# A change to a kernel

A Trainium2 kernel in Tile for eight cores. Each change is traced through the code before it is run; then its result is given, and at the end why.

## The inputs

From the reference program:

~~~python
D_MODEL = 1024
BATCH = 1
SEQ = 256
DEPTH = 2
CHUNK = 64
N_EVEN = (DEPTH + 1) // 2
N_ODD = DEPTH // 2
EPS = 1e-6
ADA_SCALE = 0.5
MIX_WIDTH = D_MODEL
POOL_WIDTH = MIX_WIDTH // 2
POOL_WINDOWS = (2, 4, 8, 16)
N_POOL = len(POOL_WINDOWS)
POOL_GROUP = POOL_WIDTH // N_POOL
S5_WIDTH = MIX_WIDTH - POOL_WIDTH
S5_GROUP = 16
S5_GROUPS = S5_WIDTH // S5_GROUP
S5_STATE = 64
S5_DT_MIN = 1e-3
S5_DT_MAX = 1e-1
M2_INNER = 2 * D_MODEL
M2_HEADDIM = 64
M2_HEADS = M2_INNER // M2_HEADDIM
M2_GROUPS = 8
M2_HPG = M2_HEADS // M2_GROUPS
M2_STATE = 128
M2_CONV = 4
M2_BC = M2_GROUPS * M2_STATE
M2_CONV_DIM = M2_INNER + 2 * M2_BC
M2_PROJ = M2_INNER + M2_CONV_DIM + M2_HEADS
M2_DT_MIN = 1e-3
M2_DT_MAX = 1e-1
FFN_HIDDEN = 2816
N_EXPERTS = 8
TOP_K = 2
EXPERT_HIDDEN = 3584
kernel_name = "hybrid_pool_s5_ssd_moe_streaming_trunk"
~~~

## The kernel

This version passes the check below. Parts that the changes do not touch are left out, as marked.

~~~python
import contextlib
import math
import ml_dtypes
import numpy as np
import concourse.bass as bass
from concourse import mybir
from concourse.kernels.custom_comms.mesh import (
    tile_mesh_allgather_device,
    tile_mesh_alltoall_device,
)
F32 = mybir.dt.float32
BF16 = mybir.dt.bfloat16
I32 = mybir.dt.int32
U32 = mybir.dt.uint32
AF = mybir.ActivationFunctionType
OP = mybir.AluOpType
AX = mybir.AxisListType
PSUM = bass.MemoryType.PSUM
RG = [list(range(8))]
P = 128
T = 256
D = 1024
ND = 8
EPS = 1e-6
CAP = 128
MAGIC = 12582912.0
def input_shard_spec():
    A = ("core_a", "core_b", "hbm")
# ... lines 29 to 85 left out
def kernel(tc, ins, outs):
# ... lines 87 to 89 left out
    V, S, G, PE, Q = nc.vector, nc.scalar, nc.gpsimd, nc.tensor, nc.sync
# ... lines 91 to 98 left out
    with (
        tc.tile_pool(name="const", bufs=1) as cp,
        tc.tile_pool(name="slots", bufs=17) as sp,
        tc.tile_pool(name="big", bufs=4) as bp,
        tc.tile_pool(name="psum", bufs=8, space=PSUM) as pp,
        contextlib.ExitStack() as stack,
        contextlib.ExitStack() as stack_m,
    ):
        uid = [0]
        def nm(s):
            uid[0] += 1
            return f"{s}_{uid[0]}"
        def ps(shape, dt=F32):
            n = nm("ps")
            return pp.tile(shape, dt, name=n, tag="ps")
        def slot(shape, dt=BF16):
            n = nm("slot")
            return sp.tile(shape, dt, name=n, tag="slot")
        def big(shape, dt=BF16):
            n = nm("big")
            return bp.tile(shape, dt, name=n, tag="big")
        cur = [None]
        def phase(name):
            stack.close()
            cur[0] = stack.enter_context(tc.tile_pool(name=name, bufs=1))
        def keep(shape, dt, name):
            return cp.tile(shape, dt, name=name, tag=name)
        def cst(shape, dt, name):
            return cur[0].tile(shape, dt, name=name, tag=name)
        def wk(shape, dt, tag, bufs=2):
            return cur[0].tile(shape, dt, name=nm(tag), tag=tag, bufs=bufs)
        def uk(shape, dt, tag, bufs=1):
            return cp.tile(shape, dt, name=nm(tag), tag=tag, bufs=bufs)
        phase("ph0")
        evac_i = [0]
        act_last = [None]
        def evac(out, in_):
            evac_i[0] += 1
            if evac_i[0] % 2:
                return V.tensor_copy(out=out, in_=in_)
            act_last[0] = S.copy(out=out, in_=in_)
            return act_last[0]
        def in_order(inst, before):
            tc.add_manual_dep(
                inst.ins,
                before.ins.name,
                mybir.DependencyInfo(mybir.DependencyClass.NoSync, mybir.DependencyReason.DATA),
                reason="engine_order",
            )
        def table(func, before):
            t = S.preload_act_table(func)
            in_order(t, before)
            return t
        todo = []
        def later(nbytes, fn):
            todo.append((nbytes, fn))
        def gated(inst, gate):
            if gate is not None:
                tc.add_manual_dep(
                    inst.ins,
                    gate.ins.name,
                    mybir.DependencyInfo(mybir.DependencyClass.Sync, mybir.DependencyReason.DATA),
                    reason="load_gate",
                )
        def release(gate, budget):
            left = budget * 1e6
            while todo and left > 0:
                n, fn = todo.pop(0)
                left -= n
                gated(fn(), gate)
# ... lines 169 to 173 left out
        S.dma_start(out=ca[:], in_=ca_d[:, :])
        S.dma_start(out=lam[:, 0, :], in_=ins["s5_lam_re"][0].rearrange("(k g) p -> k (g p)", k=2))
        S.dma_start(out=lam[:, 1, :], in_=ins["s5_lam_im"][0].rearrange("(k g) p -> k (g p)", k=2))
# ... lines 177 to 184 left out
        ident, iota, trow = ca[:, 0:128], ca[:, 128:256], ca[:, 128:384]
# ... lines 186 to 226 left out
        ustrict, causal = cb[:, 0:128], cb[:, 128:256]
        w_r = keep([P, ND, 8], BF16, "w_r")
        soon(lambda: G.dma_start(out=w_r[:], in_=ins["moe_w_router"][0].rearrange("(d p) e -> p d e", p=P)))
        b_r = keep([P, 8], BF16, "b_r")
        soon(lambda: G.dma_start(out=b_r[:], in_=ins["moe_b_router"][0:1, :].to_broadcast([P, 8])))
        eid = keep([P, 1], F32, "eid")
# ... lines 233 to 240 left out
        for hf in range(2):
# ... lines 242 to 251 left out
        for wt, key in ((w_fg, "ffn_w_gate"), (w_fu, "ffn_w_up")):
# ... lines 253 to 258 left out
        for i, wt in enumerate((ada_a1, ada_b1)):
            later(7.5e5, lambda i=i, wt=wt: Q.dma_start(out=wt[:], in_=ins["ada_w"][1, :, i * 3072 : (i + 1) * 3072]))
        wm = ins["m2_w_in"][0].rearrange("(d p) c -> p d c", p=P)
        w_ma = slot([P, ND, 512])
        w_mb = slot([P, ND, 264])
        for wt, o, off, mul, n in ((w_mb, 256, 6144, 4, 4), (w_ma, 256, 2048, 256, 256), (w_mb, 0, 4096, 128, 128), (w_mb, 128, 5120, 128, 128), (w_ma, 0, 0, 256, 256)):
            later(n * 2048, lambda wt=wt, o=o, off=off, mul=mul, n=n: Q.dma_start(out=wt[:, :, o : o + n], in_=wm[:, :, bass.ds(pid * mul + off, n)]))
        w_mo = slot([P, 2, D])
# ... lines 267 to 271 left out
        def expert_loads(put, store):
            for q in range(7):
                for key, v in (("g", wg_v), ("u", wu_v)):
                    def go(hf, key=key, v=v, q=q):
                        if hf == 0:
                            store[key].append(slot([P, ND, 512]))
                        return Q.dma_start(out=store[key][q][:, hf * 4 : hf * 4 + 4, :], in_=v[:, hf * 4 : hf * 4 + 4, q * 512 : (q + 1) * 512])
                    put(5e5, lambda go=go: go(0))
                    put(5e5, lambda go=go: go(1))
            for q in range(7):
                def god(hf, q=q):
                    if hf == 0:
                        store["d"].append(slot([P, 4, D]))
                    return Q.dma_start(out=store["d"][q][:, hf * 2 : hf * 2 + 2, :], in_=wd_v[:, q * 4 + hf * 2 : q * 4 + hf * 2 + 2, :])
# ... lines 286 to 310 left out
        def warm(n):
            o = ps([P, 512])
            for _ in range(n):
                PE.matmul(o[:, 0:384], lhsT=ident, rhs=ca[:, 0:384], start=True, stop=True)
        def transpose(out, in_, idn):
            PE.transpose(out, in_, idn)
# ... lines 317 to 319 left out
        def mod_mul(blocks):
            mp = ps([P, 512])
            for j, w in enumerate(blocks):
                PE.matmul(mp[:, j : j + 1], lhsT=w, rhs=cT[:], start=True, stop=True)
            return mp
        def mod_send(tag, mp, n):
            mine = keep([P, n], F32, "mm" + tag)
            g = V.tensor_copy(out=mine[:], in_=mp[:, 0:n])
            every = keep([P, 8, n], F32, "me" + tag)
            gates.append(g)
            tile_mesh_allgather_device(tc, every[:], mine[:], "R p f -> S p R f", replica_groups=RG)
            return every
        def blocks_of(t, n):
            return [t[:, j * 128 : (j + 1) * 128] for j in range(n)]
        def mod_recv(every, l, lo, n):
            m = mod[l][:, lo : lo + n]
            V.tensor_reduce(out=m, in_=every[:].rearrange("p r f -> p f r"), op=OP.add, axis=AX.X)
            V.tensor_add(out=m, in0=m, in1=adab[:, l, lo : lo + n])
        def norm_scale(l, i):
            V.scalar_tensor_tensor(out=gain[l][:, 2 * i, :], in0=mod[l][:, 8 + 24 * i : 16 + 24 * i], scalar=1.0, in1=ng[:, l, 2 * i, :], op0=OP.add, op1=OP.mult)
        def branch_gate(l, i):
            V.tensor_mul(out=gain[l][:, 2 * i + 1, :], in0=mod[l][:, 16 + 24 * i : 24 + 24 * i], in1=ng[:, l, 2 * i + 1, :])
        manual = tc.manual_schedule(engines={mybir.EngineType.DVE, mybir.EngineType.Activation, mybir.EngineType.PE, mybir.EngineType.Pool})
        stack_m.enter_context(manual)
        MUL, ADD, SUB = OP.mult, OP.add, OP.subtract
        TWO_PI = 6.283185
# ... lines 346 to 353 left out
        V.tensor_scalar(out=cth[:, 1:2], in0=cth[:, 0:1], scalar1=0.5, scalar2=0.5, op0=MUL, op1=ADD)
        V.tensor_mul(out=cT[:], in0=cth[:, 1:2], in1=cps[:, 0:1])
# ... lines 356 to 362 left out
        V.tensor_scalar(out=lr, in0=lp_[:, 0:2], scalar1=-1e-4, scalar2=None, op0=OP.min)
        V.tensor_copy(out=li, in_=lp_[:, 2:4])
        V.scalar_tensor_tensor(out=xn[:, 1, :], in0=x_tok[:, 1, :], scalar=1.0, in1=x_tok[:, 1, :], op0=MUL, op1=MUL, accum_out=ss[:, 1:2])
        mine_a = keep([P, 16], F32, "mma")
        V.tensor_copy(out=mine_a[:], in_=mpa[:, 0:16])
# ... lines 368 to 375 left out
        def interleave(*gens):
            live = list(gens)
            while live:
                for g in list(live):
                    try:
                        next(g)
                    except StopIteration:
                        live.remove(g)
        def newton(box):
            yield from rsqrt_steps(ss[:], [P, 2], 1.0 / D, "rs0", box)
# ... lines 386 to 407 left out
        S.activation(sn, phi, AF.Sin, scale=TWO_PI)
        S.activation(cs_, aph, AF.Sin, scale=-TWO_PI, bias=epsc[:, 1:2])
# ... lines 410 to 418 left out
        V.tensor_copy(out=par[:], in_=pt[:, 0:164])
# ... lines 420 to 434 left out
        def bk(ap):
            return ap.unsqueeze(2).to_broadcast([P, 2, 16])
        def table_steps():
            for k in range(2):
                V.tensor_scalar(out=ang[:, k * T : (k + 1) * T], in0=trow, scalar1=phi[:, k : k + 1], scalar2=None, op0=MUL)
                yield
            V.tensor_scalar(out=rnd, in0=ang, scalar1=MAGIC, scalar2=MAGIC, op0=ADD, op1=SUB)
            yield
            V.tensor_sub(out=ang, in0=ang, in1=rnd)
            S.activation(sinT, ang, AF.Sin, scale=TWO_PI)
            yield
            V.scalar_tensor_tensor(out=aab, in0=ang, scalar=-1.0, in1=ang, op0=MUL, op1=OP.max)
            S.activation(cosT, aab, AF.Sin, scale=-TWO_PI, bias=epsc[:, 1:2])
            yield
        def factor_steps():
# ... lines 450 to 475 left out
            for ri in range(2):
                for k in range(2):
                    V.tensor_tensor(
                        out=bbd[:, 2 * ri + k, :].rearrange("p (g h) -> p g h", g=4),
                        in0=bb[:, 4 + ri, k, :].unsqueeze(1).to_broadcast([P, 4, 16]),
                        in1=bmask[:, k, :].unsqueeze(2).to_broadcast([P, 4, 16]),
                        op=MUL,
                    )
            yield
        h0T = big([P, ND, T])
        def h0_steps():
            mod_recv(ev_a, 0, 0, 16)
# ... lines 488 to 490 left out
            for q in range(2):
                for dd in range(4):
                    d = 4 * q + dd
                    if q:
                        S.activation(h0T[:, d, :], hpzs[q][:, dd, :], AF.Identity, bias=m0[:, d : d + 1], scale=g0[:, 0, d : d + 1])
                    else:
                        V.tensor_scalar(out=h0T[:, d, :], in0=hpzs[q][:, dd, :], scalar1=g0[:, 0, d : d + 1], scalar2=m0[:, d : d + 1], op0=MUL, op1=ADD)
                        yield
        m0, g0 = mod[0], gain[0]
        tb_, fs_, hs_ = table_steps(), factor_steps(), h0_steps()
        for _ in range(2):
# ... lines 502 to 507 left out
        for i in range(2):
            for k in range(2):
                V.tensor_tensor(
                    out=cbd[:, i, k, :].rearrange("c (g p) -> c g p", g=2),
                    in0=sc[:, i, :].unsqueeze(1).to_broadcast([64, 2, 64]),
                    in1=cmask[:, k, :].unsqueeze(2).to_broadcast([64, 2, 64]),
                    op=MUL,
                )
# ... lines 516 to 520 left out
        for i in range(4):
            transpose(btp[:, i * 128 : (i + 1) * 128], bbd[:, i, :], ident)
        next(tb_)
        bT = cst([64, 4, P], BF16, "bT")
        V.tensor_copy(out=bT[:].rearrange("p a b -> p (a b)"), in_=btp[:])
        u5b = cst([64, T], BF16, "u5b")
        V.tensor_copy(out=u5b[:], in_=up[:, 0:T])
        u5s = cst([64, T], F32, "u5s")
        S.copy(out=u5s[:], in_=up[:, 0:T])
        bu = slot([P, 2, 512])
        for ri in range(2):
            b_ = ps([P, 512])
            for k in range(2):
                PE.matmul(b_[:, k * T : (k + 1) * T], lhsT=bT[:, 2 * ri + k, :], rhs=u5b[:], start=True, stop=True)
            (S.copy if ri else V.tensor_copy)(out=bu[:, ri, :], in_=b_[:])
        utp = ps([P, 512])
        for i in range(2):
            for d in range(ND):
                PE.matmul(utp[:, i * 128 : (i + 1) * 128], lhsT=h0T[:, d, i * 128 : (i + 1) * 128], rhs=w_in[:, d, 64:192], start=d == 0, stop=d == ND - 1)
        ut = cst([P, 2, P], BF16, "ut")
        act_last[0] = S.copy(out=ut[:].rearrange("p i c -> p (i c)"), in_=utp[:, 0:256])
        table(AF.Gelu_apprx_tanh, act_last[0])
        pop = ps([P, 512])
        for i in range(2):
# ... lines 545 to 551 left out
        def scan(z, w):
            for k in range(2):
                V.tensor_tensor_scan(
                    out=z[:, k * T : (k + 1) * T],
                    data0=mag[:, k : k + 1].to_broadcast([P, T]),
                    data1=w[:, k * T : (k + 1) * T],
                    initial=0.0,
                    op0=MUL,
                    op1=ADD,
                )
        V.tensor_mul(out=a0, in0=bur, in1=cosT)
        V.tensor_mul(out=a3, in0=bur, in1=sinT)
        V.tensor_mul(out=a1, in0=bui, in1=sinT)
        V.tensor_mul(out=a2, in0=bui, in1=cosT)
        V.tensor_add(out=wr, in0=a0, in1=a1)
        V.tensor_sub(out=wi_, in0=a2, in1=a3)
        scan(zr, wr)
        ctp = ps([P, 4, 64], BF16)
        for i in range(2):
            for k in range(2):
                transpose(ctp[:, 2 * i + k, :], cbd[:, i, k, :], ident[0:64, 0:64])
        cTm = cst([P, 6, 64], BF16, "cTm")
        S.copy(out=cTm[:, 0:2, :], in_=ctp[:, 0:2, :])
        S.activation(cTm[:, 2:4, :], ctp[:, 0:2, :], AF.Copy, scale=-1.0)
        S.activation(cTm[:, 4:6, :], ctp[:, 2:4, :], AF.Copy, scale=-1.0)
        mpb = mod_mul(blocks_of(ada_b0, 32))
        V.tensor_mul(out=pr[:, 0, :], in0=zr, in1=cosT)
        V.tensor_mul(out=pr[:, 2, :], in0=zr, in1=sinT)
        scan(zi, wi_)
        ev_b = mod_send("b", mpb, 32)
        V.tensor_mul(out=pr[:, 1, :], in0=zi, in1=sinT)
        V.tensor_mul(out=pr[:, 3, :], in0=zi, in1=cosT)
# ... lines 584 to 591 left out
        V.scalar_tensor_tensor(out=ypre[:], in0=u5s[:], scalar=s5d, in1=yp[0:64, 0:T], op0=MUL, op1=ADD)
        yg = cst([64, T], BF16, "yg")
        gt = S.activation(yg[:], ypre[:], AF.Gelu_apprx_tanh)
        release(gt, 1.2)
        yga = cst([64, 8, T], BF16, "yga")
        tile_mesh_allgather_device(tc, yga[:], yg[:], "R p f -> S p R f", replica_groups=RG)
        pooled = cst([P, T], BF16, "pooled")
        V.tensor_mul(out=pooled[:], in0=pop[:, 0:T], in1=invc[:])
        ymix = cst([P, T], BF16, "ymix")
        ypp = ps([P, 512])
        PE.matmul(ypp[64:128, 0:T], lhsT=pool_w[:], rhs=pooled[:], start=True, stop=True)
        S.activation(ymix[64:128, :], ypp[64:128, 0:T], AF.Copy, scale=psc)
        warm(12)
        gl = ps([P, 512])
        for r in range(8):
            PE.matmul(gl[0:64, 0:T], lhsT=w_glu[:, r, :], rhs=yga[:, r, :], start=r == 0, stop=r == 7)
        sg = cst([64, T], F32, "sg")
        S.activation(sg[:], gl[0:64, 0:T], AF.Tanh, scale=0.5)
        V.tensor_scalar(out=sg[:], in0=sg[:], scalar1=0.5, scalar2=0.5, op0=MUL, op1=ADD)
        V.tensor_mul(out=ymix[0:64, :], in0=sg[:], in1=yg[:])
        def down(rs_in, pairs):
            last = None
            for d0 in range(0, ND, 2):
                o = ps([P, 512])
                for dd in range(2):
                    d = d0 + dd
                    for k, (w, a) in enumerate(pairs):
                        PE.matmul(o[:, dd * T : (dd + 1) * T], lhsT=w[:, d * 128 : (d + 1) * 128], rhs=a, start=k == 0, stop=k == len(pairs) - 1)
                last = evac(
                    rs_in[:, :, d0 * 32 : d0 * 32 + 64].rearrange("p s (d t) -> p d s t", d=2),
                    o[:].rearrange("p (d s t) -> p d s t", d=2, s=8),
                )
            return last
        rs_in = big([P, 8, 256])
        gt = down(rs_in, [(w_out, ymix[:])])
        release(gt, 1.2)
        xT = keep([P, ND, 32], F32, "xT")
        xp = ps([P, 512], BF16)
        for d in range(ND):
            transpose(xp[:, d * 32 : (d + 1) * 32], x_own[:, d * 128 : (d + 1) * 128], ident[0:32, 0:32])
        V.tensor_copy(out=xT[:].rearrange("p d t -> p (d t)"), in_=xp[:, 0:256])
        def flat(ap):
            return ap.rearrange("p d t -> p (d t)")
        def bc_t(ap):
            return ap.unsqueeze(1).to_broadcast([P, ND, 32])
        def bc_d(ap):
            return ap.unsqueeze(2).to_broadcast([P, ND, 32])
        def exchange_reduce(rs_in, extra=False, nwarm=10):
            f = 288 if extra else 256
            rs_out = big([P, 8, f])
            tile_mesh_alltoall_device(tc, rs_out[:], rs_in[:], replica_groups=RG)
            table(AF.Sqrt, act_last[0])
            warm(nwarm)
            acc = ps([P, ND, 32])
            for r in range(8):
                PE.matmul(flat(acc[:]), lhsT=ident, rhs=rs_out[:, r, 0:256], start=r == 0, stop=r == 7)
            return acc, rs_out
        def sumsq(src):
            sqt = uk([P, ND, 32], BF16, "sqt")
            S.activation(sqt[:], src, AF.Square)
            o = ps([P, 512])
            for d in range(ND):
                PE.matmul(o[:, 0:32], lhsT=ones, rhs=sqt[:, d, :], start=d == 0, stop=d == ND - 1)
            return o[:, 0:32]
        def inv_rms(sm, n, tag):
            s = uk([P, 32], F32, tag + "s")
            act_last[0] = S.activation(s[:], sm, AF.Sqrt, scale=1.0 / n, bias=epsc[:, 0:1])
            r = uk([P, 32], F32, tag + "r")
            V.reciprocal(out=r[:], in_=s[:])
            return r
        def add_branch(acc, gain, pre=None):
            sm = sumsq(acc[:])
            ga = uk([P, ND, 32], F32, "ga")
            V.tensor_tensor(out=ga[:], in0=acc[:], in1=bc_d(gain), op=OP.mult)
            if pre is not None:
                sv = uk([P, 32], F32, "sv")
                V.tensor_mul(out=sv[:], in0=sm, in1=pre[:])
                V.tensor_mul(out=sv[:], in0=sv[:], in1=pre[:])
                sm = sv[:]
            r = inv_rms(sm, D, "ra")
            if pre is not None:
                r2_ = uk([P, 32], F32, "r2_")
                V.tensor_mul(out=r2_[:], in0=r[:], in1=pre[:])
                r = r2_
            t = uk([P, ND, 32], F32, "tb")
            V.tensor_tensor(out=t[:], in0=ga[:], in1=bc_t(r[:]), op=OP.mult)
            V.tensor_add(out=flat(xT[:]), in0=flat(xT[:]), in1=flat(t[:]))
        def modulated(gain, shift, budget, func, nwarm=14):
            sm = sumsq(xT[:])
            xg = uk([P, ND, 32], F32, "xg")
            V.tensor_tensor(out=xg[:], in0=xT[:], in1=bc_d(gain), op=OP.mult)
            r = inv_rms(sm, D, "rm")
            table(func, act_last[0])
            t = uk([P, ND, 32], F32, "tc")
            V.tensor_tensor(out=t[:], in0=xg[:], in1=bc_t(r[:]), op=OP.mult)
            h = uk([P, ND, 32], BF16, "hown", bufs=2)
            gt = V.tensor_tensor(out=h[:], in0=t[:], in1=bc_d(shift), op=OP.add)
            release(gt, budget)
            ha = big([P, 8, 256])
            tile_mesh_allgather_device(tc, ha[:], flat(h[:]), "R p f -> S p R f", replica_groups=RG)
            warm(nwarm)
            return ha
        acc, _ = exchange_reduce(rs_in)
        mod_recv(ev_b, 0, 16, 32)
        branch_gate(0, 0)
        norm_scale(0, 1)
        branch_gate(0, 1)
        add_branch(acc, g0[:, 1, :])
        ha = modulated(g0[:, 2, :], m0[:, 24:32], 2.4, AF.Silu, nwarm=0)
        ev_c = mod_send("c", mod_mul(blocks_of(ada_a1, 24) + blocks_of(ada_b1, 24)), 48)
        warm(8)
        hpf = keep([4, 4], F32, "hpf")
        V.tensor_copy(out=hpf[:, 0:3], in_=hp[:])
        S.activation(hpf[:, 3:4], hpf[:, 1:2], AF.Exp)
        drh = keep([4, 2], F32, "drh")
        V.tensor_scalar(out=drh[:], in0=cf[0:4, 516:518], scalar1=hpf[:, 2:3], scalar2=None, op0=OP.mult)
        cvp = ps([P, 4, 8], BF16)
        for b in range(4):
            transpose(cvp[:, b, 0:5], cvr[:, b * 128 : (b + 1) * 128], ident[0:5, 0:5])
        cv = keep([P, 4, 5], F32, "cv")
        V.tensor_copy(out=cv[:], in_=cvp[:, :, 0:5])
        mnp = ps([P, 512], BF16)
        transpose(mnp[:, 0:2], m2n[:], ident[0:2, 0:2])
        m2ng = keep([P, 2], F32, "m2ng")
        V.tensor_copy(out=m2ng[:], in_=mnp[:, 0:2])
        dps = ps([P, 512])
        PE.matmul(dps[:, 0:2], lhsT=cf[0:4, 518:646], rhs=drh[:], start=True, stop=True)
        dcol = keep([P, 2], F32, "dcol")
        V.tensor_copy(out=dcol[:], in_=dps[:, 0:2])
        cdg = slot([P, 16, P])
        for k in range(4):
            for b in range(4):
                V.tensor_scalar(out=cdg[:, 4 * k + b, :], in0=ident, scalar1=cv[:, b, k : k + 1], scalar2=None, op0=OP.mult)
        phase("ph1")
        def hd(ha, d):
            return ha[:, :, d * 32 : (d + 1) * 32]
        act = cst([P, 3, T], BF16, "ffn_act")
        for b, w in ((0, 128), (1, 128), (2, 96)):
            gp, upz = ps([P, 512]), ps([P, 512])
            for o, wt in ((gp, w_fg), (upz, w_fu)):
                for d in range(ND):
                    PE.matmul(o[0:w, 0:T], lhsT=wt[:, d, b * 128 : b * 128 + w], rhs=hd(ha, d), start=d == 0, stop=d == ND - 1)
            gs = wk([P, T], F32, "gs")
            S.activation(gs[0:w, :], gp[0:w, 0:T], AF.Silu)
            V.tensor_mul(out=act[0:w, b, :], in0=gs[0:w, :], in1=upz[0:w, 0:T])
        rs_in = big([P, 8, 256])
        gt = down(rs_in, [(w_fd[:, 0, :], act[:, 0, :]), (w_fd[:, 1, :], act[:, 1, :]), (w_fd[0:96, 2, :], act[0:96, 2, :])])
        release(gt, 1.2)
        mod_recv(ev_c, 1, 0, 48)
        for i in range(2):
            norm_scale(1, i)
            branch_gate(1, i)
        acc, _ = exchange_reduce(rs_in)
        add_branch(acc, g0[:, 3, :])
        m1, g1 = mod[1], gain[1]
        ha = modulated(g1[:, 0, :], m1[:, 0:8], 4.5, AF.Softplus)
        phase("ph2")
        asel = cst([4, 516], F32, "asel")
        V.tensor_scalar(out=asel[:], in0=cf[0:4, 0:516], scalar1=hpf[:, 3:4], scalar2=-1.0, op0=OP.mult, op1=OP.mult)
        xbc = cst([P, 4, 3 + T], BF16, "xbc")
        V.memset(xbc[:, :, 0:3], 0.0)
        def proj(wt, lo, n):
            o = ps([P, 512])
            for d in range(ND):
                PE.matmul(o[0:n, 0:T], lhsT=wt[:, d, lo : lo + n], rhs=hd(ha, d), start=d == 0, stop=d == ND - 1)
            return o[0:n, 0:T]
        onesf = ones_row(cst, V)
        dtp = proj(w_mb, 256, 4)
        dtr = cst([4, 2, T], F32, "dtr")
        dtv, csv = (dtr[:, i, :] for i in range(2))
        table(AF.Exp, S.activation(dtv, dtp, AF.Softplus, bias=hpf[:, 0:1]))
        V.tensor_tensor_scan(out=csv, data0=onesf[:], data1=dtv, initial=0.0, op0=OP.mult, op1=OP.add)
        def project(b, wt, lo):
            evac(xbc[:, b, 3 : 3 + T], proj(wt, lo, 128))
        project(2, w_mb, 0)
        project(3, w_mb, 128)
        tkp = ps([P, 512])
        for i in range(2):
            tsl = slice(i * 128, (i + 1) * 128)
            transpose(tkp[:, 4 * i : 4 * i + 4], dtv[:, tsl], identf[0:4, 0:4])
            PE.matmul(tkp[:, 8 + 4 * i : 12 + 4 * i], lhsT=csv[:, tsl], rhs=asel[:, 0:4], start=True, stop=True)
        tok = cst([P, 2, 2, 4], F32, "tok")
        V.tensor_copy(out=tok[:].rearrange("p a b c -> p (a b c)"), in_=tkp[:, 0:16])
        csb = [ps([P, 512]) for _ in range(2)]
        for j in range(4):
            PE.matmul(csb[j // 2][:, (j % 2) * T : (j % 2 + 1) * T], lhsT=asel[:, 4 + 128 * j : 132 + 128 * j], rhs=csv, start=True, stop=True)
        project(0, w_ma, 256)
        project(1, w_ma, 384)
        dec = cst([P, 4, 384], BF16, "dec")
        last = None
        for j in range(4):
            src = csb[j // 2][:, (j % 2) * T : (j % 2 + 1) * T]
            seg = wk([P, 384], F32, "seg")
            V.tensor_scalar(out=seg[:, 0:256], in0=src, scalar1=tok[:, 1, 0, j : j + 1], scalar2=0.0, op0=OP.subtract, op1=OP.min)
            V.tensor_scalar(out=seg[:, 256:384], in0=src[:, 128:256], scalar1=tok[:, 1, 1, j : j + 1], scalar2=0.0, op0=OP.subtract, op1=OP.min)
            last = S.activation(dec[:, j, :], seg[:], AF.Exp)
        table(AF.Silu, last)
        xc = cst([P, 4, T], BF16, "xc")
        for b in (2, 3, 0, 1):
            o = ps([P, 512])
            for k in range(4):
                PE.matmul(o[:, 0:T], lhsT=cdg[:, 4 * k + b, :], rhs=xbc[:, b, k : k + T], start=k == 0, stop=k == 3)
            in_order(S.activation(xc[:, b, :], o[:, 0:T], AF.Silu, bias=cv[:, b, 4:5]), last)
        cbp = ps([P, 512])
        PE.matmul(cbp[:, 0:256], lhsT=xc[:, 2, 0:128], rhs=xc[:, 3, :], start=True, stop=True)
        PE.matmul(cbp[:, 256:384], lhsT=xc[:, 2, 128:256], rhs=xc[:, 3, 128:256], start=True, stop=True)
        xtp = ps([P, 2, 256], BF16)
        for i in range(2):
            for b in range(2):
                transpose(xtp[:, i, b * 128 : (b + 1) * 128], xc[:, b, i * 128 : (i + 1) * 128], ident)
        zs = cst([P, 2, T], F32, "zs")
        for b in range(2):
            in_order(S.activation(zs[:, b, :], proj(w_ma, b * 128, 128), AF.Silu), last)
        cbm = cst([P, 384], BF16, "cbm")
        V.tensor_mul(out=cbm[:, 0:128], in0=cbp[:, 0:128], in1=causal)
        V.tensor_mul(out=cbm[:, 256:384], in0=cbp[:, 256:384], in1=causal)
        S.copy(out=cbm[:, 128:256], in_=cbp[:, 128:256])
        xst = cst([P, 2, 4, 64], BF16, "xst")
        for i in range(2):
            V.tensor_tensor(
                out=xst[:, i],
                in0=xtp[:, i, :].rearrange("p (j c) -> p j c", j=4),
                in1=tok[:, 0, i, :].unsqueeze(2).to_broadcast([P, 4, 64]),
                op=OP.mult,
            )
        ytp = [ps([P, 512]) for _ in range(2)]
        for j in range(4):
            mm = wk([P, 384], BF16, "mm")
            V.tensor_mul(out=mm[:], in0=dec[:, j, :], in1=cbm[:])
            o = ytp[j // 2][(j % 2) * 64 : (j % 2 + 1) * 64, 0:T]
            PE.matmul(o, lhsT=xst[:, 0, j, :], rhs=mm[:, 0:256], start=True, stop=False)
            PE.matmul(o[:, 128:256], lhsT=xst[:, 1, j, :], rhs=mm[:, 256:384], start=False, stop=True)
        gy = cst([P, 2, T], BF16, "gy")
        sq2 = cst([P, 2, T], F32, "sq2")
        for b in range(2):
            yb = wk([P, T], F32, "yb")
            V.scalar_tensor_tensor(out=yb[:], in0=xc[:, b, :], scalar=dcol[:, b : b + 1], in1=ytp[b][:, 0:T], op0=OP.mult, op1=OP.add)
            V.tensor_mul(out=yb[:], in0=yb[:], in1=zs[:, b, :])
            S.activation(sq2[:, b, :], yb[:], AF.Square)
            V.tensor_scalar(out=gy[:, b, :], in0=yb[:], scalar1=m2ng[:, b : b + 1], scalar2=None, op0=OP.mult)
        rs_in = big([P, 8, 288])
        V.tensor_add(out=rs_in[:, :, 256:288], in0=sq2[:, 0, :].rearrange("p (s t) -> p s t", s=8), in1=sq2[:, 1, :].rearrange("p (s t) -> p s t", s=8))
        gt = down(rs_in, [(w_mo[:, 0, :], gy[:, 0, :]), (w_mo[:, 1, :], gy[:, 1, :])])
        release(gt, 1.2)
        acc, rs_out = exchange_reduce(rs_in, extra=True)
        ssp = ps([P, 512])
        for r in range(8):
            PE.matmul(ssp[:, 0:32], lhsT=ones, rhs=rs_out[:, r, 256:288], start=r == 0, stop=r == 7)
        rm = inv_rms(ssp[:, 0:32], 2048, "rq")
        add_branch(acc, g1[:, 1, :], pre=rm)
        ha = modulated(g1[:, 2, :], m1[:, 24:32], 100.0, AF.Silu)
        phase("ph3")
        hc = big([P, ND, T])
        for hf, cp_ in ((0, V.tensor_copy), (1, S.copy)):
            cp_(
                out=hc[:, 4 * hf : 4 * hf + 4, :].rearrange("p d (r t) -> p d r t", r=8),
                in_=ha[:].rearrange("p r (d t) -> p d r t", d=ND)[:, 4 * hf : 4 * hf + 4],
            )
        sel = cst([P, 2], BF16, "sel")
        gate = cst([P, 2], F32, "gate")
        for i in range(2):
            lp = ps([P, 512])
            for d in range(ND):
                PE.matmul(lp[:, 0:8], lhsT=hc[:, d, i * 128 : (i + 1) * 128], rhs=w_r[:, d, :], start=d == 0, stop=d == ND - 1)
            lg = wk([P, 8], F32, "lg")
            V.tensor_add(out=lg[:], in0=lp[:, 0:8], in1=b_r[:])
            tv = wk([P, 8], F32, "tv")
            ti = wk([P, 8], U32, "ti")
            V.max_with_indices(tv[:], ti[:], lg[:])
            tf = wk([P, 2], F32, "tf")
            V.tensor_copy(out=tf[:], in_=ti[:, 0:2])
            mk = wk([P, 2], F32, "mk")
            V.tensor_scalar(out=mk[:], in0=tf[:], scalar1=eid[:, 0:1], scalar2=None, op0=OP.is_equal)
            df = wk([P, 2], F32, "df")
            V.tensor_sub(out=df[:, 0:1], in0=tv[:, 0:1], in1=tv[:, 1:2])
            S.activation(df[:, 1:2], df[:, 0:1], AF.Tanh, scale=0.5)
            w2 = wk([P, 2], F32, "w2")
            V.tensor_scalar(out=w2[:, 0:1], in0=df[:, 1:2], scalar1=0.5, scalar2=0.5, op0=OP.mult, op1=OP.add)
            V.tensor_scalar(out=w2[:, 1:2], in0=df[:, 1:2], scalar1=-0.5, scalar2=0.5, op0=OP.mult, op1=OP.add)
            V.tensor_add(out=sel[:, i : i + 1], in0=mk[:, 0:1], in1=mk[:, 1:2])
            V.tensor_mul(out=w2[:], in0=w2[:], in1=mk[:])
            V.tensor_add(out=gate[:, i : i + 1], in0=w2[:, 0:1], in1=w2[:, 1:2])
        ht = big([P, 2, D])
        for i in range(2):
            hq = ps([P, D], BF16)
            for d in range(ND):
                transpose(hq[:, d * 128 : (d + 1) * 128], hc[:, d, i * 128 : (i + 1) * 128], ident)
            S.copy(out=ht[:, i, :], in_=hq[:])
        selp = ps([P, 512])
        PE.matmul(selp[:, 0:1], lhsT=ustrict, rhs=sel[:, 0:1], start=True, stop=True)
        PE.matmul(selp[:, 1:2], lhsT=ones, rhs=sel[:, 0:1], start=True, stop=False)
        PE.matmul(selp[:, 1:2], lhsT=ustrict, rhs=sel[:, 1:2], start=False, stop=True)
        PE.matmul(selp[:, 2:3], lhsT=ones, rhs=sel[:, 0:1], start=True, stop=False)
        PE.matmul(selp[:, 2:3], lhsT=ones, rhs=sel[:, 1:2], start=False, stop=True)
        pos = cst([P, 3], F32, "pos")
        V.tensor_copy(out=pos[:], in_=selp[:, 0:3])
        self_ = cst([P, 2], F32, "self_")
        V.tensor_copy(out=self_[:], in_=sel[:])
        cnt = cst([1, 2], I32, "cnt")
        V.tensor_copy(out=cnt[:, 0:1], in_=pos[0:1, 2:3])
        V.tensor_scalar(out=cnt[:, 1:2], in0=pos[0:1, 2:3], scalar1=1.0, scalar2=float(CAP), op0=OP.max, op1=OP.min)
        gu = [ps([P, 4, P]) for _ in range(4)]
        for t in gu:
            V.memset(t[:], 0.0)
        rs_in = big([P, 8, 256])
        def expert_pass(first, width):
            if first == 0:
                wts = first_pass
            else:
                wts = {"g": [], "u": [], "d": []}
                expert_loads(lambda n, fn: fn(), wts)
            w_g, w_u, w_d = wts["g"], wts["u"], wts["d"]
            pm = cst([P, 2, P], BF16, f"pm{first}")
            pg = cst([P, 2, P], BF16, f"pg{first}")
            po = cst([P, 2], F32, f"po{first}")
            V.tensor_scalar(out=po[:], in0=pos[:, 0:2], scalar1=float(-first), scalar2=None, op0=OP.add)
            for i in range(2):
                V.tensor_scalar(out=pm[:, i, :], in0=iota, scalar1=po[:, i : i + 1], scalar2=self_[:, i : i + 1], op0=OP.is_equal, op1=OP.mult)
                V.tensor_scalar(out=pg[:, i, :], in0=pm[:, i, :], scalar1=gate[:, i : i + 1], scalar2=None, op0=OP.mult)
            hs = cst([P, ND, P], BF16, f"hs{first}")
            for q in range(2):
                o = ps([P, 4, P])
                for dd in range(4):
                    d = 4 * q + dd
                    for i in range(2):
                        PE.matmul(o[:, dd, :], lhsT=ht[:, i, d * 128 : (d + 1) * 128], rhs=pm[:, i, :], start=i == 0, stop=i == 1)
                evac(hs[:, 4 * q : 4 * q + 4, :], o[:])
            ptp = ps([P, T], BF16)
            for i in range(2):
                transpose(ptp[:, i * 128 : (i + 1) * 128], pg[:, i, :], ident)
            pT = cst([P, T], BF16, f"pT{first}")
            evac(pT[:], ptp[:])
            ac = cst([P, 28, P], BF16, "moe_act")
            for q in range(7):
                gp, up_ = gu[2 * (q % 2)], gu[2 * (q % 2) + 1]
                for o, wt in ((gp, w_g[q]), (up_, w_u[q])):
                    for b in range(4):
                        for d in range(ND):
                            oo, hh = o[:, b, :], hs[:, d, :]
                            if width is not None:
                                oo, hh = oo.shape_from_register(width), hh.shape_from_register(width)
                            PE.matmul(oo, lhsT=wt[:, d, b * 128 : (b + 1) * 128], rhs=hh, start=d == 0, stop=d == ND - 1)
                gs = wk([P, 4, P], F32, "mgs")
                S.activation(gs[:], gp[:], AF.Silu)
                V.tensor_mul(out=ac[:, 4 * q : 4 * q + 4, :], in0=gs[:], in1=up_[:])
            yo = [ps([P, 512]) for _ in range(2)]
            for k in range(28):
                for hf in range(2):
                    PE.matmul(yo[hf][:], lhsT=ac[:, k, :], rhs=w_d[k // 4][:, k % 4, hf * 512 : (hf + 1) * 512], start=k == 0, stop=k == 27)
            ys = cst([P, D], BF16, f"ys{first}")
            for hf in range(2):
                evac(ys[:, hf * 512 : (hf + 1) * 512], yo[hf][:])
            return ys, pT
        stack_m.close()
# ... lines 946 to 948 left out
        with tc.manual_schedule(engines={mybir.EngineType.PE}):
            PE.move_shape([width], [((1, n_w),)])
            ys, pT = expert_pass(0, width)
        down(rs_in, [(ys, pT[:])])
        warm(8)
        with tc.If(n_e > CAP):
            ys2, pT2 = expert_pass(CAP, None)
            down(rs_in, [(ys, pT[:]), (ys2, pT2[:])])
        acc, _ = exchange_reduce(rs_in, nwarm=0)
        add_branch(acc, g1[:, 3, :])
        xb = uk([P, ND, 32], BF16, "hown", bufs=2)
        V.tensor_copy(out=flat(xb[:]), in_=flat(xT[:]))
        op_ = ps([P, 256], BF16)
        for d in range(ND):
            q = d // 2
            transpose(op_[32 * q : 32 * q + 32, (d % 2) * 128 : (d % 2 + 1) * 128], xb[:, d, :], ident)
        of = cst([P, 256], BF16, "of")
        V.tensor_copy(out=of[:], in_=op_[:])
        oa = big([P, 8, 256])
        tile_mesh_allgather_device(tc, oa[:], of[:], "R p f -> S p R f", replica_groups=RG)
        ov = outs[0][0].rearrange("(r t) f -> t r f", r=8)
        for q in range(4):
            (Q, S)[q % 2].dma_start(out=ov[:, :, q * 256 : (q + 1) * 256], in_=oa[32 * q : 32 * q + 32, :, :])
def ones_row(cst, V):
    t = cst([4, T], F32, "ones_row")
    V.memset(t[:], 1.0)
    return t
~~~

## The check

Each version is built for the chip and then run in the instruction-level simulator with its race detector on. The run must end, and the outputs must be finite and agree with the reference within bounds. A version can fail by a data race, a semaphore race, a deadlock, NaN or inf, wrong values, a read of memory that it has not written, or a refusal by the build. The simulator fills memory that was never written with NaN and refuses most reads of bytes that still belong to an earlier tile. Tile gives a tile its slot at its first write; tiles of one tag take their slots in the order in which the code first writes them, while other ready work may be reordered; a deadlock over slots is found when the kernel is built. The race detector takes semaphore waits and drains, with what follows from them, as order. Queue order serves between TensorE's matmuls and transposes, except in the row-tile case below; on another engine it does not order a compute instruction's write after an earlier compute instruction's read, whatever the distance. It also counts as data races, when nothing orders them, two engines on one PSUM bank and 32-partition quadrant, reads included; two matmuls from different row tiles of one tiling mode into one bank and quadrant; and two Pool instructions in which different Q7 cores both read or both write the same 16 partitions, the cores being counted from each operand's start partition. A wait on an engine's compute instruction covers its earlier compute instructions. Most reads of SBUF or PSUM bytes last written under another tensor's name are refused, padding included.

## Change 1, to the kernel above

~~~diff
--- before.py
+++ after.py
@@ -609,7 +609,7 @@
         S.activation(sg[:], gl[0:64, 0:T], AF.Tanh, scale=0.5)
         V.tensor_scalar(out=sg[:], in0=sg[:], scalar1=0.5, scalar2=0.5, op0=MUL, op1=ADD)
         V.tensor_mul(out=ymix[0:64, :], in0=sg[:], in1=yg[:])
-        def down(rs_in, pairs):
+        def down(rs_in, pairs, between=None):
             last = None
             for d0 in range(0, ND, 2):
                 o = ps([P, 512])
@@ -617,6 +617,8 @@
                     d = d0 + dd
                     for k, (w, a) in enumerate(pairs):
                         PE.matmul(o[:, dd * T : (dd + 1) * T], lhsT=w[:, d * 128 : (d + 1) * 128], rhs=a, start=k == 0, stop=k == len(pairs) - 1)
+                if d0 == 2 and between is not None:
+                    between()
                 last = evac(
                     rs_in[:, :, d0 * 32 : d0 * 32 + 64].rearrange("p s (d t) -> p d s t", d=2),
                     o[:].rearrange("p (d s t) -> p d s t", d=2, s=8),
@@ -697,7 +699,7 @@
         norm_scale(0, 1)
         branch_gate(0, 1)
         add_branch(acc, g0[:, 1, :])
-        ha = modulated(g0[:, 2, :], m0[:, 24:32], 2.4, AF.Silu, nwarm=0)
+        ha = modulated(g0[:, 2, :], m0[:, 24:32], 3.2, AF.Silu, nwarm=0)
         ev_c = mod_send("c", mod_mul(blocks_of(ada_a1, 24) + blocks_of(ada_b1, 24)), 48)
         warm(8)
         hpf = keep([4, 4], F32, "hpf")
@@ -744,70 +746,81 @@
         acc, _ = exchange_reduce(rs_in)
         add_branch(acc, g0[:, 3, :])
         m1, g1 = mod[1], gain[1]
-        ha = modulated(g1[:, 0, :], m1[:, 0:8], 4.5, AF.Softplus)
+        ha = modulated(g1[:, 0, :], m1[:, 0:8], 5.0, AF.Softplus)
         phase("ph2")
         asel = cst([4, 516], F32, "asel")
         V.tensor_scalar(out=asel[:], in0=cf[0:4, 0:516], scalar1=hpf[:, 3:4], scalar2=-1.0, op0=OP.mult, op1=OP.mult)
         xbc = cst([P, 4, 3 + T], BF16, "xbc")
         V.memset(xbc[:, :, 0:3], 0.0)
-        def proj(wt, lo, n):
-            o = ps([P, 512])
+        def proj(o, wt, lo, n):
             for d in range(ND):
-                PE.matmul(o[0:n, 0:T], lhsT=wt[:, d, lo : lo + n], rhs=hd(ha, d), start=d == 0, stop=d == ND - 1)
-            return o[0:n, 0:T]
+                PE.matmul(o, lhsT=wt[:, d, lo : lo + n], rhs=hd(ha, d), start=d == 0, stop=d == ND - 1)
         onesf = ones_row(cst, V)
-        dtp = proj(w_mb, 256, 4)
+        dtp = ps([4, 512])
+        proj(dtp[:, 0:T], w_mb, 256, 4)
         dtr = cst([4, 2, T], F32, "dtr")
         dtv, csv = (dtr[:, i, :] for i in range(2))
-        table(AF.Exp, S.activation(dtv, dtp, AF.Softplus, bias=hpf[:, 0:1]))
+        table(AF.Exp, S.activation(dtv, dtp[:, 0:T], AF.Softplus, bias=hpf[:, 0:1]))
         V.tensor_tensor_scan(out=csv, data0=onesf[:], data1=dtv, initial=0.0, op0=OP.mult, op1=OP.add)
-        def project(b, wt, lo):
-            evac(xbc[:, b, 3 : 3 + T], proj(wt, lo, 128))
-        project(2, w_mb, 0)
-        project(3, w_mb, 128)
+        bcp = ps([P, 2, T])
+        for b in range(2):
+            proj(bcp[:, b, :], w_mb, b * 128, 128)
+        V.tensor_copy(out=xbc[:, 2:4, 3 : 3 + T], in_=bcp[:])
         tkp = ps([P, 512])
         for i in range(2):
             tsl = slice(i * 128, (i + 1) * 128)
+            PE.matmul(tkp[:, 8 + 4 * i : 12 + 4 * i], lhsT=csv[:, tsl], rhs=asel[:, 0:4], start=True, stop=True)
             transpose(tkp[:, 4 * i : 4 * i + 4], dtv[:, tsl], identf[0:4, 0:4])
-            PE.matmul(tkp[:, 8 + 4 * i : 12 + 4 * i], lhsT=csv[:, tsl], rhs=asel[:, 0:4], start=True, stop=True)
         tok = cst([P, 2, 2, 4], F32, "tok")
-        V.tensor_copy(out=tok[:].rearrange("p a b c -> p (a b c)"), in_=tkp[:, 0:16])
+        tokf = tok[:].rearrange("p a b c -> p (a b c)")
+        V.tensor_copy(out=tokf[:, 0:8], in_=tkp[:, 0:8])
+        V.tensor_scalar(out=tokf[:, 8:16], in0=tkp[:, 8:16], scalar1=-1.0, scalar2=None, op0=OP.mult)
         csb = [ps([P, 512]) for _ in range(2)]
         for j in range(4):
             PE.matmul(csb[j // 2][:, (j % 2) * T : (j % 2 + 1) * T], lhsT=asel[:, 4 + 128 * j : 132 + 128 * j], rhs=csv, start=True, stop=True)
-        project(0, w_ma, 256)
-        project(1, w_ma, 384)
+        xsp = ps([P, 2, T])
+        for b in range(2):
+            proj(xsp[:, b, :], w_ma, 256 + b * 128, 128)
+        V.tensor_copy(out=xbc[:, 0:2, 3 : 3 + T], in_=xsp[:])
         dec = cst([P, 4, 384], BF16, "dec")
         last = None
         for j in range(4):
             src = csb[j // 2][:, (j % 2) * T : (j % 2 + 1) * T]
-            seg = wk([P, 384], F32, "seg")
-            V.tensor_scalar(out=seg[:, 0:256], in0=src, scalar1=tok[:, 1, 0, j : j + 1], scalar2=0.0, op0=OP.subtract, op1=OP.min)
-            V.tensor_scalar(out=seg[:, 256:384], in0=src[:, 128:256], scalar1=tok[:, 1, 1, j : j + 1], scalar2=0.0, op0=OP.subtract, op1=OP.min)
-            last = S.activation(dec[:, j, :], seg[:], AF.Exp)
+            S.activation(dec[:, j, 0:256], src, AF.Exp, bias=tok[:, 1, 0, j : j + 1])
+            last = S.activation(dec[:, j, 256:384], src[:, 128:256], AF.Exp, bias=tok[:, 1, 1, j : j + 1])
         table(AF.Silu, last)
         xc = cst([P, 4, T], BF16, "xc")
-        for b in (2, 3, 0, 1):
-            o = ps([P, 512])
-            for k in range(4):
-                PE.matmul(o[:, 0:T], lhsT=cdg[:, 4 * k + b, :], rhs=xbc[:, b, k : k + T], start=k == 0, stop=k == 3)
-            in_order(S.activation(xc[:, b, :], o[:, 0:T], AF.Silu, bias=cv[:, b, 4:5]), last)
+        for b0 in (2, 0):
+            o = ps([P, 2, T])
+            for b in (b0, b0 + 1):
+                for k in range(4):
+                    PE.matmul(o[:, b - b0, :], lhsT=cdg[:, 4 * k + b, :], rhs=xbc[:, b, k : k + T], start=k == 0, stop=k == 3)
+            for b in (b0, b0 + 1):
+                S.activation(xc[:, b, :], o[:, b - b0, :], AF.Silu, bias=cv[:, b, 4:5])
+        zp = ps([P, 2, T])
+        proj(zp[:, 0, :], w_ma, 0, 128)
         cbp = ps([P, 512])
         PE.matmul(cbp[:, 0:256], lhsT=xc[:, 2, 0:128], rhs=xc[:, 3, :], start=True, stop=True)
         PE.matmul(cbp[:, 256:384], lhsT=xc[:, 2, 128:256], rhs=xc[:, 3, 128:256], start=True, stop=True)
+        proj(zp[:, 1, :], w_ma, 128, 128)
+        cbm = cst([P, 384], BF16, "cbm")
+        V.tensor_mul(out=cbm[:, 0:128], in0=cbp[:, 0:128], in1=causal)
+        V.tensor_copy(out=cbm[:, 128:256], in_=cbp[:, 128:256])
+        V.tensor_mul(out=cbm[:, 256:384], in0=cbp[:, 256:384], in1=causal)
         xtp = ps([P, 2, 256], BF16)
         for i in range(2):
             for b in range(2):
                 transpose(xtp[:, i, b * 128 : (b + 1) * 128], xc[:, b, i * 128 : (i + 1) * 128], ident)
         zs = cst([P, 2, T], F32, "zs")
-        for b in range(2):
-            in_order(S.activation(zs[:, b, :], proj(w_ma, b * 128, 128), AF.Silu), last)
-        cbm = cst([P, 384], BF16, "cbm")
-        V.tensor_mul(out=cbm[:, 0:128], in0=cbp[:, 0:128], in1=causal)
-        V.tensor_mul(out=cbm[:, 256:384], in0=cbp[:, 256:384], in1=causal)
-        S.copy(out=cbm[:, 128:256], in_=cbp[:, 128:256])
+        S.activation(zs[:], zp[:], AF.Silu)
+        mms = []
+        def mixing(j):
+            mm = wk([P, 384], BF16, "mm", bufs=4)
+            V.scalar_tensor_tensor(out=mm[:], in0=dec[:, j, :], scalar=1.0, in1=cbm[:], op0=OP.min, op1=OP.mult)
+            mms.append(mm)
         xst = cst([P, 2, 4, 64], BF16, "xst")
         for i in range(2):
+            mixing(i)
             V.tensor_tensor(
                 out=xst[:, i],
                 in0=xtp[:, i, :].rearrange("p (j c) -> p j c", j=4),
@@ -816,22 +829,30 @@
             )
         ytp = [ps([P, 512]) for _ in range(2)]
         for j in range(4):
-            mm = wk([P, 384], BF16, "mm")
-            V.tensor_mul(out=mm[:], in0=dec[:, j, :], in1=cbm[:])
+            if j >= 2:
+                mixing(j)
+            mm = mms[j]
             o = ytp[j // 2][(j % 2) * 64 : (j % 2 + 1) * 64, 0:T]
             PE.matmul(o, lhsT=xst[:, 0, j, :], rhs=mm[:, 0:256], start=True, stop=False)
             PE.matmul(o[:, 128:256], lhsT=xst[:, 1, j, :], rhs=mm[:, 256:384], start=False, stop=True)
+        zsg = cst([P, 2, T], F32, "zsg")
+        for b in range(2):
+            S.activation(zsg[:, b, :], zs[:, b, :], AF.Copy, scale=m2ng[:, b : b + 1])
         gy = cst([P, 2, T], BF16, "gy")
         sq2 = cst([P, 2, T], F32, "sq2")
+        ybs = []
         for b in range(2):
             yb = wk([P, T], F32, "yb")
             V.scalar_tensor_tensor(out=yb[:], in0=xc[:, b, :], scalar=dcol[:, b : b + 1], in1=ytp[b][:, 0:T], op0=OP.mult, op1=OP.add)
-            V.tensor_mul(out=yb[:], in0=yb[:], in1=zs[:, b, :])
-            S.activation(sq2[:, b, :], yb[:], AF.Square)
-            V.tensor_scalar(out=gy[:, b, :], in0=yb[:], scalar1=m2ng[:, b : b + 1], scalar2=None, op0=OP.mult)
+            V.tensor_mul(out=gy[:, b, :], in0=yb[:], in1=zsg[:, b, :])
+            ybs.append(yb)
+        for b in range(2):
+            V.tensor_mul(out=sq2[:, b, :], in0=ybs[b][:], in1=zs[:, b, :])
+        S.activation(sq2[:], sq2[:], AF.Square)
         rs_in = big([P, 8, 288])
-        V.tensor_add(out=rs_in[:, :, 256:288], in0=sq2[:, 0, :].rearrange("p (s t) -> p s t", s=8), in1=sq2[:, 1, :].rearrange("p (s t) -> p s t", s=8))
-        gt = down(rs_in, [(w_mo[:, 0, :], gy[:, 0, :]), (w_mo[:, 1, :], gy[:, 1, :])])
+        def sq_sum():
+            V.tensor_add(out=rs_in[:, :, 256:288], in0=sq2[:, 0, :].rearrange("p (s t) -> p s t", s=8), in1=sq2[:, 1, :].rearrange("p (s t) -> p s t", s=8))
+        gt = down(rs_in, [(w_mo[:, 0, :], gy[:, 0, :]), (w_mo[:, 1, :], gy[:, 1, :])], sq_sum)
         release(gt, 1.2)
         acc, rs_out = exchange_reduce(rs_in, extra=True)
         ssp = ps([P, 512])
@@ -841,42 +862,42 @@
         add_branch(acc, g1[:, 1, :], pre=rm)
         ha = modulated(g1[:, 2, :], m1[:, 24:32], 100.0, AF.Silu)
         phase("ph3")
-        hc = big([P, ND, T])
-        for hf, cp_ in ((0, V.tensor_copy), (1, S.copy)):
-            cp_(
-                out=hc[:, 4 * hf : 4 * hf + 4, :].rearrange("p d (r t) -> p d r t", r=8),
-                in_=ha[:].rearrange("p r (d t) -> p d r t", d=ND)[:, 4 * hf : 4 * hf + 4],
-            )
-        sel = cst([P, 2], BF16, "sel")
-        gate = cst([P, 2], F32, "gate")
-        for i in range(2):
-            lp = ps([P, 512])
+        gu = [ps([P, 4, P]) for _ in range(4)]
+        for t in gu:
+            V.memset(t[:], 0.0)
+        def tokens(d, i):
+            return ha[:, 4 * i : 4 * i + 4, d * 32 : (d + 1) * 32]
+        lp = ps([P, 2, 8])
+        for i in range(2):
             for d in range(ND):
-                PE.matmul(lp[:, 0:8], lhsT=hc[:, d, i * 128 : (i + 1) * 128], rhs=w_r[:, d, :], start=d == 0, stop=d == ND - 1)
-            lg = wk([P, 8], F32, "lg")
-            V.tensor_add(out=lg[:], in0=lp[:, 0:8], in1=b_r[:])
-            tv = wk([P, 8], F32, "tv")
-            ti = wk([P, 8], U32, "ti")
-            V.max_with_indices(tv[:], ti[:], lg[:])
-            tf = wk([P, 2], F32, "tf")
-            V.tensor_copy(out=tf[:], in_=ti[:, 0:2])
-            mk = wk([P, 2], F32, "mk")
-            V.tensor_scalar(out=mk[:], in0=tf[:], scalar1=eid[:, 0:1], scalar2=None, op0=OP.is_equal)
-            df = wk([P, 2], F32, "df")
-            V.tensor_sub(out=df[:, 0:1], in0=tv[:, 0:1], in1=tv[:, 1:2])
-            S.activation(df[:, 1:2], df[:, 0:1], AF.Tanh, scale=0.5)
-            w2 = wk([P, 2], F32, "w2")
-            V.tensor_scalar(out=w2[:, 0:1], in0=df[:, 1:2], scalar1=0.5, scalar2=0.5, op0=OP.mult, op1=OP.add)
-            V.tensor_scalar(out=w2[:, 1:2], in0=df[:, 1:2], scalar1=-0.5, scalar2=0.5, op0=OP.mult, op1=OP.add)
-            V.tensor_add(out=sel[:, i : i + 1], in0=mk[:, 0:1], in1=mk[:, 1:2])
-            V.tensor_mul(out=w2[:], in0=w2[:], in1=mk[:])
-            V.tensor_add(out=gate[:, i : i + 1], in0=w2[:, 0:1], in1=w2[:, 1:2])
-        ht = big([P, 2, D])
+                PE.matmul(lp[:, i, :], lhsT=tokens(d, i), rhs=w_r[:, d, :], start=d == 0, stop=d == ND - 1)
+        hqs = []
         for i in range(2):
             hq = ps([P, D], BF16)
             for d in range(ND):
-                transpose(hq[:, d * 128 : (d + 1) * 128], hc[:, d, i * 128 : (i + 1) * 128], ident)
-            S.copy(out=ht[:, i, :], in_=hq[:])
+                transpose(hq[:, d * 128 : (d + 1) * 128], tokens(d, i), ident)
+            hqs.append(hq)
+        lg = cst([P, 2, 8], F32, "lg")
+        V.tensor_tensor(out=lg[:], in0=lp[:], in1=b_r[:].unsqueeze(1).to_broadcast([P, 2, 8]), op=OP.add)
+        tv = cst([P, 2, 8], F32, "tv")
+        ti = cst([P, 2, 8], U32, "ti")
+        for i in range(2):
+            V.max_with_indices(tv[:, i, :], ti[:, i, :], lg[:, i, :])
+        tf = cst([P, 2, 2], F32, "tf")
+        V.tensor_copy(out=tf[:], in_=ti[:, :, 0:2])
+        mk = cst([P, 2, 2], F32, "mk")
+        V.tensor_scalar(out=mk[:], in0=tf[:], scalar1=eid[:, 0:1], scalar2=None, op0=OP.is_equal)
+        sel = cst([P, 2], BF16, "sel")
+        V.tensor_add(out=sel[:], in0=mk[:, :, 0], in1=mk[:, :, 1])
+        self_ = cst([P, 2], F32, "self_")
+        V.tensor_add(out=self_[:], in0=mk[:, :, 0], in1=mk[:, :, 1])
+        df = cst([P, 2], F32, "df")
+        V.tensor_sub(out=df[:], in0=tv[:, :, 0], in1=tv[:, :, 1])
+        th = cst([P, 2], F32, "th")
+        ht = big([P, 2, D])
+        S.copy(out=ht[:, 0, :], in_=hqs[0][:])
+        S.activation(th[:], df[:], AF.Tanh, scale=0.5)
+        S.copy(out=ht[:, 1, :], in_=hqs[1][:])
         selp = ps([P, 512])
         PE.matmul(selp[:, 0:1], lhsT=ustrict, rhs=sel[:, 0:1], start=True, stop=True)
         PE.matmul(selp[:, 1:2], lhsT=ones, rhs=sel[:, 0:1], start=True, stop=False)
@@ -885,14 +906,16 @@
         PE.matmul(selp[:, 2:3], lhsT=ones, rhs=sel[:, 1:2], start=False, stop=True)
         pos = cst([P, 3], F32, "pos")
         V.tensor_copy(out=pos[:], in_=selp[:, 0:3])
-        self_ = cst([P, 2], F32, "self_")
-        V.tensor_copy(out=self_[:], in_=sel[:])
+        gate = cst([P, 2], F32, "gate")
+        w2 = cst([P, 2, 2], F32, "w2")
         cnt = cst([1, 2], I32, "cnt")
         V.tensor_copy(out=cnt[:, 0:1], in_=pos[0:1, 2:3])
         V.tensor_scalar(out=cnt[:, 1:2], in0=pos[0:1, 2:3], scalar1=1.0, scalar2=float(CAP), op0=OP.max, op1=OP.min)
-        gu = [ps([P, 4, P]) for _ in range(4)]
-        for t in gu:
-            V.memset(t[:], 0.0)
+        def gate_steps():
+            V.tensor_scalar(out=w2[:, :, 0], in0=th[:], scalar1=0.5, scalar2=0.5, op0=OP.mult, op1=OP.add)
+            V.tensor_scalar(out=w2[:, :, 1], in0=th[:], scalar1=-0.5, scalar2=0.5, op0=OP.mult, op1=OP.add)
+            V.tensor_mul(out=w2[:], in0=w2[:], in1=mk[:])
+            V.tensor_add(out=gate[:], in0=w2[:, :, 0], in1=w2[:, :, 1])
         rs_in = big([P, 8, 256])
         def expert_pass(first, width):
             if first == 0:
@@ -907,6 +930,9 @@
             V.tensor_scalar(out=po[:], in0=pos[:, 0:2], scalar1=float(-first), scalar2=None, op0=OP.add)
             for i in range(2):
                 V.tensor_scalar(out=pm[:, i, :], in0=iota, scalar1=po[:, i : i + 1], scalar2=self_[:, i : i + 1], op0=OP.is_equal, op1=OP.mult)
+            if first == 0:
+                gate_steps()
+            for i in range(2):
                 V.tensor_scalar(out=pg[:, i, :], in0=pm[:, i, :], scalar1=gate[:, i : i + 1], scalar2=None, op0=OP.mult)
             hs = cst([P, ND, P], BF16, f"hs{first}")
             for q in range(2):
~~~

### Trace

1. The hunks in order.
- `down` gains `between`, called after the `d0 == 2` matmuls.
- Load budgets go from 2.4 to 3.2 and from 4.5 to 5.0 (tag "slot", queue Q).
- ph2 projections now write `dtp`, `bcp`, `xsp` and `zp`, one PSUM bank each.
- `tkp`: matmul and transpose swap; `tok[:,1]` is negated.
- `seg` goes; Exp reads `csb` directly, and the clamp moves into `mixing`.
- Convolutions share a bank in pairs; `cbm` moves wholly to Vector; `mm` gets 4 buffers; `zsg` is new; `sq2` is squared in place.
- ph3: `gu` is cleared first, `hc` goes, `ha` slices become stationary operands, routing is batched, and `gate_steps` moves into `expert_pass`.

2. Does `between` leave part of `rs_in` unwritten, or disorder the writes? The evacuations write columns 0:64, 64:128, 128:192 and 192:256 of each 288 row. `sq_sum` writes 256:288 before the second evacuation. All 288 are written before the alltoall. The other callers pass no `between`. `gt` is still the last evacuation.

3. Can the larger budgets block slots? Visible sizes are 1.5 MB for `ada_a1`/`ada_b1` and 772*2048 = 1.58 MB for `w_ma`/`w_mb`; FFN and output weights come to about 2.7 MB by shape. With `ada_b0` and `w_out` that is near 6.9 MB before the expert tiles. Releases before `cdg` were 8.1 MB plus overshoot and are now 8.9, so about three expert tiles may precede `cdg`. Live then: three FFN tiles, two ada, `w_ma`, `w_mb`, `w_mo`, three experts and `cdg`, twelve of 17; the ph0 slot tiles seen have had their readers. After the 5.0 release about 16.4 MB is out, so about ten expert tiles, plus `w_ma`, `w_mb`, `w_mo` and `cdg`: about fourteen. The ada and FFN tiles free without any later load. Part of the list is left out, but about three slots are still spare.

4. PSUM groups. In `bcp`, b=0 runs d=0..7 to its stop before b=1 starts. The PSUM page of the Trainium skill says a start clears bits over the bank and leaves data. Group 0 is complete, so its sums stay. The same holds for `xsp`, for both conv halves (k=0..3, then the next b), and for `zp`, where `cbp` in between is another bank. In `lp`, i=0 ends before i=1. In `tkp` every piece is a single instruction with K=4 at partition 0, hence one row tile; the fp32 transpose after the matmul leaves columns 8:16 alone.

5. PSUM slots in ph2, eight banks. First writes: `dtp`, `bcp`, `tkp`, `csb` twice, `xsp`, conv, conv, then `zp` as the ninth. `zp` needs `dtp`, freed by Softplus. `cbp` needs `bcp`, freed by the Vector copy that precedes `tok`. `xtp` takes `tkp`. `ytp` takes the `csb` pair, freed by the Exps, which precede the conv Silus on ScalarE. Those Exps wait for `tok` and the matmuls into `csb`. PE reaches the convs without waiting for those Exps. No cycle appears. Bank readers: `dec` reads `csb` on ScalarE while PE writes `xsp`, another bank. `cbp` now has one reader engine.

6. Values of `dec`. `tok` flattened has dt in 0:8 and A*cs in 8:16, so the negated half is `tok[:,1,i,j]`. Exp with that bias gives exp(cs_t - cs_s), as before without the clamp. For t below s the exponent is positive. Over up to 127 steps, with dt near 0.1 and a large A, it may pass 88, and then fp32 and bf16 give inf. Is inf consumed as inf? `mixing` computes `min(dec, 1.0) * cbm`, and min(inf, 1) is 1, which equals the old exp(min(x, 0)). The masked triangle of `cbm` is 0, so the product is 0, not NaN. Nothing else reads `dec`. What stays open is whether an inf stored in `dec` is itself refused, and whether the drawn A reaches it; `m2` A values are not printed. The upper triangle of row block 0, columns 128:256, is wholly causal and never positive.

7. The `mm` buffers: four tiles, j=0,1 made before the `xst` halves and j=2,3 in the loop, so `mms[j]` is the right one. `yb` has two buffers and both stay live in `ybs`; no third is asked for. `gy` = yb*(zs*m2ng) equals the old product. `sq2` = (yb*zs)^2, written by Vector, squared on ScalarE, read by Vector: Tile tracks both edges. `zsg` has a [P,1] scale, as `psc` had. SBUF: ph2 loses 3072 bytes of `seg`, gains 1536 for `mm` and 2048 for `zsg`, so +512 bytes.

8. Tables and parity. `project` called `evac` four times; removing four keeps `evac_i` parity. `act_last` for `table(AF.Sqrt, ...)` is set anew in `down`. The dropped `in_order` calls are covered by manual ScalarE order: the Silus stand after `table(AF.Silu, last)`.

9. Token indices. Old `hc[p,d,r*32+t]` = `ha[p,r,d*32+t]`; half i holds r = 4i..4i+3. `tokens(d, i)` gives [P,4,32] in that order, 128 columns, for d=0, d=4 (columns 128:160) and d=7 (224:256) alike. It is now a stationary operand with steps 256 and 1. Is that legal? Partition dim 0 steps one row and the operand layout carries several free steps, so the hardware form fits. The moving side already took such a pattern in `hd`. Whether the builder's shape test takes three dims for `lhsT` and for `transpose` is not shown; the Trainium skill does not say.

10. ph3 banks: `gu` four, `lp`, `hq` twice and `selp` make eight. The ninth, `o` for `hs`, takes `lp`, freed by `lg`. Later the second `o`, `ptp` and `yo` reuse the banks of `hq`, `selp` and the first `o`. The `gu` memsets need only banks whose readers ended by the end of `modulated`. `rs_in`, `ha` and `ht` need fewer "big" slots than before.

11. Routing. `lg` reads one PSUM input and one SBUF broadcast. `ti[:, :, 0:2]` and `mk[:, :, k]` match the old per-i values; `self_` is the same fp32 sum. `w2[:, :, 0]` uses `th`, written by Tanh before `gate_steps`. `gate` is written before `pg` reads it when first is 0, and persists for the second pass. `pm` does not need `gate`.

12. Weighing. No race, lost write or slot cycle is found. The riskiest new access is the unclamped Exp into `dec`; it is closed for values by `op0=OP.min` with 1.0, but a refusal of an intermediate inf remains possible. Next is the three-dim stationary operand. The forecast is a pass, with non-finite on the way as the leading alternative.

Verdict before the run: it passes the check (chance of passing: 70 in 100).

### Result

The version was refused by the build.

~~~text
AssertionError: matmul: the stationary operand (lhsT) lowers to [[2048, 128], [256, 4], [1, 32]], which must be a [K, M] pattern with exactly one free dimension (got 3 dims including the partition dim); slice or rearrange lhsT so its free dims merge (the compiler back end: "RHS AP can only have one free dimension")
~~~

## Why change 1 failed

Another version passed the same check. Against the failing version:

~~~diff
--- before.py
+++ after.py
@@ -773,21 +773,22 @@
             transpose(tkp[:, 4 * i : 4 * i + 4], dtv[:, tsl], identf[0:4, 0:4])
         tok = cst([P, 2, 2, 4], F32, "tok")
         tokf = tok[:].rearrange("p a b c -> p (a b c)")
-        V.tensor_copy(out=tokf[:, 0:8], in_=tkp[:, 0:8])
-        V.tensor_scalar(out=tokf[:, 8:16], in0=tkp[:, 8:16], scalar1=-1.0, scalar2=None, op0=OP.mult)
+        V.tensor_copy(out=tokf, in_=tkp[:, 0:16])
         csb = [ps([P, 512]) for _ in range(2)]
         for j in range(4):
             PE.matmul(csb[j // 2][:, (j % 2) * T : (j % 2 + 1) * T], lhsT=asel[:, 4 + 128 * j : 132 + 128 * j], rhs=csv, start=True, stop=True)
         xsp = ps([P, 2, T])
         for b in range(2):
             proj(xsp[:, b, :], w_ma, 256 + b * 128, 128)
-        V.tensor_copy(out=xbc[:, 0:2, 3 : 3 + T], in_=xsp[:])
         dec = cst([P, 4, 384], BF16, "dec")
         last = None
         for j in range(4):
             src = csb[j // 2][:, (j % 2) * T : (j % 2 + 1) * T]
-            S.activation(dec[:, j, 0:256], src, AF.Exp, bias=tok[:, 1, 0, j : j + 1])
-            last = S.activation(dec[:, j, 256:384], src[:, 128:256], AF.Exp, bias=tok[:, 1, 1, j : j + 1])
+            seg = wk([P, 384], F32, "seg")
+            V.tensor_scalar(out=seg[:, 0:256], in0=src, scalar1=tok[:, 1, 0, j : j + 1], scalar2=0.0, op0=OP.subtract, op1=OP.min)
+            V.tensor_scalar(out=seg[:, 256:384], in0=src[:, 128:256], scalar1=tok[:, 1, 1, j : j + 1], scalar2=0.0, op0=OP.subtract, op1=OP.min)
+            last = S.activation(dec[:, j, :], seg[:], AF.Exp)
+        V.tensor_copy(out=xbc[:, 0:2, 3 : 3 + T], in_=xsp[:])
         table(AF.Silu, last)
         xc = cst([P, 4, T], BF16, "xc")
         for b0 in (2, 0):
@@ -816,7 +817,7 @@
         mms = []
         def mixing(j):
             mm = wk([P, 384], BF16, "mm", bufs=4)
-            V.scalar_tensor_tensor(out=mm[:], in0=dec[:, j, :], scalar=1.0, in1=cbm[:], op0=OP.min, op1=OP.mult)
+            V.tensor_mul(out=mm[:], in0=dec[:, j, :], in1=cbm[:])
             mms.append(mm)
         xst = cst([P, 2, 4, 64], BF16, "xst")
         for i in range(2):
@@ -865,8 +866,14 @@
         gu = [ps([P, 4, P]) for _ in range(4)]
         for t in gu:
             V.memset(t[:], 0.0)
+        hc = big([P, ND, T])
+        for lo, hi, cp_ in ((0, 3, V.tensor_copy), (5, 8, S.copy), (3, 5, V.tensor_copy)):
+            cp_(
+                out=hc[:, lo:hi, :].rearrange("p d (r t) -> p d r t", r=8),
+                in_=ha[:].rearrange("p r (d t) -> p d r t", d=ND)[:, lo:hi],
+            )
         def tokens(d, i):
-            return ha[:, 4 * i : 4 * i + 4, d * 32 : (d + 1) * 32]
+            return hc[:, d, i * 128 : (i + 1) * 128]
         lp = ps([P, 2, 8])
         for i in range(2):
             for d in range(ND):
~~~

The refusal comes from `tokens(d, i)`, which returns `ha[:, 4 * i : 4 * i + 4, d * 32 : (d + 1) * 32]`. `ha` is `big([P, 8, 256])`, so a partition row holds 8 * 256 = 2048 elements. The slice takes 4 blocks at a step of 256 and 32 adjacent elements in each, which is the printed `[[2048, 128], [256, 4], [1, 32]]`. The two free dims could merge only if the block step were 32. The stationary operand may have exactly one free dimension; this rule comes from the message.

The likely first user is the router line `PE.matmul(lp[:, i, :], lhsT=tokens(d, i), ...)`, since it is the first `matmul` written with that operand. The message prints no source line.

`hd(ha, d)` has the same kind of stepped free dims, but it is always `rhs`, the moving side. In the kernel before change 1, `hc` protected the router: its copies laid the 8 * 32 tokens of each `d` side by side, and `hc[:, d, i * 128 : (i + 1) * 128]` is one run of 128.

The repair brings back `hc = big([P, ND, T])`, fills it with three copies covering `d` 0:3, 5:8 and 3:5, and makes `tokens` return the contiguous slice. That cures the operand and selects the same tokens.

On a chip. The build refuses this version, so no program exists and nothing reaches a chip.

The trace in hindsight. Step 9 reached the deciding operand and worked out its steps, 256 and 1. It then said "the hardware form fits", reasoning from the general operand layout and from `hd`, which is a moving operand. A form allowed on one side of a matmul was taken as support for the other. Whether the builder accepts it as `lhsT` was left open, yet step 12 ranked it below the unclamped Exp and forecast a pass.

The printed code gave a strong hint. The visible `lhsT` operands, such as `wt[:, d, lo : lo + n]`, `xst[:, 0, j, :]` and `ht[:, i, d * 128 : (d + 1) * 128]`, each have one free dimension. The earlier kernel also spent two copies on `hc` although `ha` already held the values.

Step 6's possible overflow in `dec` was a second suspicion. This result does not test it, and the passing version does not have it. The visible load sizes, the order of first writes in ph2 and the 512 bytes of SBUF growth hold.

To carry over. When a change removes a repacking copy and feeds the strided source to a matmul as `lhsT`, write out its lowered pattern and check that the free dims merge into one; a pattern accepted as `rhs` is no evidence for `lhsT`.
